# A change to a kernel

A Trainium2 kernel in Tile. Each change is traced through the code before it is run; then its result is given, and at the end why.

## The inputs

From the reference program:

~~~python
D_MODEL = 1024
BATCH = 1
SEQ = 256
DEPTH = 1
CHUNK = 64
MEM_LEN = 256
CONV_DIM = D_MODEL
CONV_WIDTH = 3
SB_HEADS = 16
SB_HEAD_DIM = 64
SB_DIM = SB_HEADS * SB_HEAD_DIM
SB_BLOCK = 128
X_HEADS = 4
X_HEAD_DIM = 256
X_DIM = X_HEADS * X_HEAD_DIM
N_BRANCH = 3
D_FF = 4 * D_MODEL
EPS = 1e-6
IN_SPLITS = [CONV_DIM, CONV_DIM, CONV_DIM, SB_DIM, SB_DIM, SB_DIM, X_DIM, N_BRANCH * D_MODEL]
IN_COLS = int(sum(IN_SPLITS))
DEPTH_2 = 2
FOX_HEADS = 8
FOX_HEAD_DIM = 64
FOX_WIDTH = FOX_HEADS * FOX_HEAD_DIM
RET_HEADS = 4
RET_HEAD_DIM = 128
RET_WIDTH = RET_HEADS * RET_HEAD_DIM
MIX_WIDTH = FOX_WIDTH + RET_WIDTH
IN_COLS_2 = 3 * FOX_WIDTH + FOX_HEADS + 4 * RET_WIDTH
D_FF_2 = 4 * D_MODEL
Q_BLOCK = 128
RET_CHUNK = 128
ROPE_BASE = 10000.0
LN_EPS = 1e-5
GN_EPS = 1e-5
DEEPNORM_ALPHA = (2 * DEPTH_2) ** 0.25
DEEPNORM_BETA = (8 * DEPTH_2) ** -0.25
_drawn_inputs = setup_inputs
def setup_inputs(seed=0):
    out = dict(first_inputs(seed))
    for name, value in second_inputs(seed + 1).items():
        if name != "x":
            out[name + "_2"] = value
    return out
def setup_inputs(seed=0):
    import zlib
    import numpy as np
    out = dict(_drawn_inputs(seed))
    spreads = {}
    factors = {'g_mix': 2.689,
     'g_mem': 8.0,
     'q_norm_g': 8.0,
     'k_norm_g': 8.0,
     'g_mlp': 3.034,
     'ret_gn_g_2': 8.0}
    for name, (base, spread) in spreads.items():
        noise = np.random.default_rng([zlib.crc32(name.encode()), seed]).standard_normal(out[name].shape)
        drawn = base * np.exp(spread * noise) if base else spread * noise
        out[name] = __import__('jax').numpy.asarray(drawn.astype(out[name].dtype))
    for name, factor in factors.items():
        out[name] = (out[name] * factor).astype(out[name].dtype)
    return out
~~~

## The kernel

This version passes the check below. Parts that the changes do not touch are left out, as marked.

~~~python
from contextlib import ExitStack
import numpy as np
import concourse.bass as bass
import concourse.tile as tile
from concourse import mybir
from concourse._compat import with_exitstack
F32 = mybir.dt.float32
F32R = mybir.dt.float32r
BF16 = mybir.dt.bfloat16
AF = mybir.ActivationFunctionType
ALU = mybir.AluOpType
AX = mybir.AxisListType
D = 1024
S = 256
DFF = 4096
NB = 5
RB = 5
WMAX = 2112
EPS = 1e-6
LN_EPS = 1e-5
ALPHA = 4.0 ** 0.25
EXPLN = "natural_log_exp_and_others"
SIGM = "sigmoid_and_others"
SILU = "silu_and_others"
# ... lines 25 to 65 left out
def build_plan():
    plan = []
    def wa(key, w, l, c0, n=256):
        plan.append((key, w, l, 0, 8, c0, n))
    def wb(key, w, l, c0, k0):
        plan.append((key, w, l, 128 * k0, 4, c0, 512))
    def mlp(tag, wu, wd, l):
        for n in range(2):
            for j in range(2):
                wb((tag, "up", n, j), wu, l, 512 * n, 4 * j)
        for g in range(2, 8):
            for c in (2 * g, 2 * g + 1):
                wa((tag, "up", c), wu, l, 256 * c)
            for n in range(2):
                wb((tag, "dn", g - 2, n), wd, l, 512 * n, 4 * (g - 2))
        for n in range(2):
            for g in (6, 7):
                wb((tag, "dn", g, n), wd, l, 512 * n, 4 * g)
# ... lines 84 to 86 left out
    for i in range(4):
# ... lines 88 to 91 left out
        wa(("cb", i), "w_in", 0, 1024 + 256 * i)
    def wbb(key, w, c0):
        for j in range(2):
            wb((*key, j), w, 0, c0, 4 * j)
# ... lines 96 to 103 left out
    for n in range(2):
        wbb(("gate", 2, n), "w_in", GT0 + 2048 + 512 * n)
    for n in range(2):
        wbb(("wy", 2, n), "w_x_out", 512 * n)
    for n in range(2):
        for j in range(2):
            wb(("wo", n, j), "w_out", 0, 512 * n, 4 * j)
    mlp("m0", "w_up", "w_down", 0)
    for l in range(2):
# ... lines 113 to 121 left out
        for j in range(2):
            wb((l, "rv", j), "w_in_2", l, RV0, 4 * j)
        for i in range(2):
            wa((l, "rg", i), "w_in_2", l, RG0 + 256 * i)
# ... lines 126 to 128 left out
        mlp(("ml", l), "w_ff1_2", "w_ff2_2", l)
    return plan
def pack_weights(inputs):
    plan = build_plan()
    flat = np.empty(sum(128 * k * n for _, _, _, _, k, _, n in plan), np.float32)
    o = 0
    for _, w, l, r0, k, c0, n in plan:
        for h in range(2):
            r = r0 + 64 * k * h
            m = 64 * k * n
            flat[o:o + m].reshape(128, k // 2, n)[:] = (
                inputs[w][l, r:r + 64 * k, c0:c0 + n].reshape(k // 2, 128, n).transpose(1, 0, 2))
            o += m
    return flat
class Stream:
    def __init__(self, nc, raw_pool, w_pool, flat):
        self.nc, self.raw_pool, self.w_pool, self.flat = nc, raw_pool, w_pool, flat
        self.plan = [(p[0], p[4], p[6]) for p in build_plan()]
        self.dma_i = self.split_i = self.used = self.freed = self.off = 0
        self.raws, self.tiles = {}, {}
        self.main = []
        self.extra = None
        self.extra_used = -1
    def lend(self, pool, last):
        self.extra = (pool, [p[0] for p in self.plan].index(last))
        self.extra_used = -1
    def slot(self, c):
        if self.extra is not None and c <= self.extra[1] and self.extra_used < self.freed:
            return 2
        return 1 if len(self.main) < NB or self.main[-NB] < self.freed else 0
    def room(self):
        c, h = divmod(self.split_i, 2)
        return c < len(self.plan) and (h == 1 or self.slot(c) > 0)
    def load(self, upto=RB):
        while self.dma_i < min(2 * len(self.plan), self.split_i + upto):
            _, k, n = self.plan[self.dma_i // 2]
            m = k * n // 2
            r = self.raw_pool.tile([128, WMAX // 2], F32, tag="raw", name="raw")[:, :m]
            self.nc.sync.dma_start(r, self.flat[self.off:self.off + 128 * m].rearrange("(p m) -> p m", p=128))
            self.off += 128 * m
            self.raws[self.dma_i] = r
            self.dma_i += 1
    def piece(self):
# ... lines 172 to 174 left out
        if h == 0:
# ... lines 176 to 180 left out
            self.tiles[c] = tuple(p.tile([128, WMAX], F32R, tag=t, name=t) for t in ("whi", "wlo"))
        hi, lo = (t[:, h * m:(h + 1) * m] for t in self.tiles[c])
        raw = self.raws.pop(self.split_i)
        nc.scalar.copy(hi, raw)
        nc.vector.tensor_tensor(lo, raw, hi.bitcast(F32), op=ALU.subtract)
        self.split_i += 1
        self.load()
    def pump(self, n):
        if self.split_i // 2 - self.used < 3:
            n += 1
        for _ in range(n):
            if self.room():
                self.piece()
    def get(self, key):
        c = self.used
        assert self.plan[c][0] == key, (self.plan[c][0], key)
        while self.split_i < 2 * (c + 1):
            assert self.room()
            self.piece()
        self.used += 1
        _, k, n = self.plan[c]
        return tuple(t[:, :k * n].rearrange("p (k n) -> p k n", n=n) for t in self.tiles.pop(c))
    def free(self, n=1):
        self.freed += n
@with_exitstack
def block_kernel(ctx: ExitStack, tc: tile.TileContext, a: dict, out: bass.AP, upto=None, dbg=None):
    nc = tc.nc
    ctx.enter_context(tc.manual_schedule())
    def pool(stack, name, bufs=1, side="left", space=None):
        kw = {} if space is None else {"space": space}
        return stack.enter_context(tc.tile_pool(name=name, bufs=bufs, side=side, reuse_waits="tile", **kw))
    kp = pool(ctx, "const")
    rp = pool(ctx, "raw", RB)
    wp = pool(ctx, "wts", NB)
    ap = pool(ctx, "act")
    accp = pool(ctx, "acc", 4, space=bass.MemoryType.PSUM)
    psum = ExitStack()
    ctx.push(psum)
    cur_ps = [None]
    sm = pool(ctx, "small", 4)
    def acc():
        return accp.tile([128, 512], F32, tag="acc", name="acc")
    def psum_mode(banks):
        psum.close()
        cur_ps[0] = (pool(psum, "aux", 4 // banks, space=bass.MemoryType.PSUM), banks)
    def aux():
        assert cur_ps[0][1] == 2
        return cur_ps[0][0].tile([128, 1024], F32, tag="aux", name="aux")
    def bank():
        assert cur_ps[0][1] == 1
        return cur_ps[0][0].tile([128, 512], F32, tag="bank", name="bank")
    psum_mode(2)
    W = Stream(nc, rp, wp, a["wpack"])
    sides = []
    def tick(n=1):
        for g in list(sides):
            if next(g, "end") == "end":
                sides.remove(g)
        W.pump(n)
    def start_side(g, now=True):
        if now:
            if next(g, "end") == "end":
                return
        sides.append(g)
    def finish(gens):
        while any(g in sides for g in gens):
            tick(0)
    def drain_sides():
        while sides:
            tick(0)
    cur_set = [None]
    def act_set(name):
        if cur_set[0] != name:
            nc.scalar.preload_act_table_set(name)
            cur_set[0] = name
    def tt(o, x, y, op):
        nc.vector.tensor_tensor(o, x, y, op=op)
    def stt(o, x, s, y, op0, op1):
        nc.vector.scalar_tensor_tensor(out=o, in0=x, scalar=s, in1=y, op0=op0, op1=op1)
    def split(hi, lo, src):
        nc.scalar.copy(hi, src)
        tt(lo, src, hi.bitcast(F32), ALU.subtract)
    def split_scaled(hi, lo, src, s):
        nc.scalar.mul(hi, src, s)
        stt(lo, src, s, hi.bitcast(F32), ALU.mult, ALU.subtract)
    def mm3(o, lh, ll, rh, rl, first, last):
        nc.tensor.matmul(o, lhsT=lh, rhs=rh, start=first, stop=False, skip_group_check=True)
        nc.tensor.matmul(o, lhsT=lh, rhs=rl, start=False, stop=False, skip_group_check=True)
        nc.tensor.matmul(o, lhsT=ll, rhs=rh, start=False, stop=last, skip_group_check=True)
    def heads(o, q, k):
        hs = [slice(64 * h, 64 * h + 64) for h in range(2)]
        for i, (a, b) in enumerate(((0, 0), (0, 1), (1, 0))):
            for h in range(2):
                nc.tensor.matmul(o[:, h, :], lhsT=q[a][hs[h]], rhs=k[b][hs[h]], start=i == 0, stop=i == 2,
                                 skip_group_check=True)
    def mm(o, l, r, first=True, last=True):
        nc.tensor.matmul(o, lhsT=l, rhs=r, start=first, stop=last, skip_group_check=True)
    def unit_a(o, w, nt, x):
        for k in range(8):
            ns = slice(nt * 128, nt * 128 + 128)
            mm3(o, w[0][:, k, ns], w[1][:, k, ns], x[0][:, k, :], x[1][:, k, :], k == 0, k == 7)
    def unit_b(o, w, t, x, k0=0, first=True, last=True):
        nk = w[0].shape[1]
        ts = slice(t * 128, t * 128 + 128)
        for k in range(nk):
            mm3(o, x[0][:, k0 + k, ts], x[1][:, k0 + k, ts], w[0][:, k, :], w[1][:, k, :],
                first and k == 0, last and k == nk - 1)
    def stream_a(key, x):
        w = W.get(key)
        p = acc()
        pv = p.rearrange("p (n t) -> p n t", n=2)
        unit_a(pv[:, 0, :], w, 0, x)
        tick()
        unit_a(pv[:, 1, :], w, 1, x)
        W.free()
        return pv
    def stream_b(key, x):
        p = [acc(), acc()]
        for j in range(2):
            w = W.get((*key, j))
            for t in range(2):
                unit_b(p[t], w, t, x, 4 * j, j == 0, j == 1)
                if t:
                    W.free()
                if not (j and t):
                    tick()
        return p
    xt = ap.tile([128, 2, D], F32, tag="tok8", name="x")
    act_set(EXPLN)
    st0 = ExitStack()
    ph0 = pool(st0, "ph0", side="right")
    xsrc = a["x"][0].rearrange("(t p) d -> p t d", p=128)
    for h in range(2):
        (nc.sync, nc.scalar)[h].dma_start(xt[:, 0, 512 * h:512 * h + 512], xsrc[:, 0, 512 * h:512 * h + 512])
    gmix = ph0.tile([128, D], F32, name="gmix")
    nc.sync.dma_start(gmix, a["g_mix"][0].partition_broadcast(128))
    ident = kp.tile([128, 128], F32, name="ident")
    nc.scalar.dma_start(ident, a["c1"][:, 0:128])
    W.load(2)
    nc.sync.dma_start(xt[:, 1, :], xsrc[:, 1, :])
    W.load()
    mh = kp.tile([128, 4], F32, name="mh")
    nc.gpsimd.memset(mh, -0.5)
    wz = ph0.tile([128, 512], BF16, name="wz")
    nc.vector.memset(wz, 0.0)
    warm = acc()
    for _ in range(13):
        nc.tensor.matmul(warm, lhsT=wz[:, 0:128], rhs=wz, start=True, stop=True)
    def rstd_of(o, ss, n, scale, eps):
        v = sm.tile([128, 4], F32, tag="v", name="v")
        nc.vector.tensor_scalar(v[:, :n], ss, scale, eps, op0=ALU.mult, op1=ALU.add)
        nc.gpsimd.tensor_tensor(o, v[:, :n], mh[:, :n], op=ALU.pow)
    def transposes(o, src, n):
        for k in range(n):
            nc.tensor.transpose(o[:, k * 128:(k + 1) * 128], src[:, k * 128:(k + 1) * 128], ident)
    def to_T(src, xT, t):
        ts = slice(t * 128, t * 128 + 128)
        for h in range(2):
            p = acc()
            transposes(p, src[:, 512 * h:512 * h + 512], 4)
            ks = slice(4 * h, 4 * h + 4)
            split(xT[0][:, ks, ts], xT[1][:, ks, ts], p.rearrange("p (k t) -> p k t", k=4))
    def rms_tok(src, gb, dst):
        ss = sm.tile([128, 1], F32, tag="ss", name="ss")
        rs = sm.tile([128, 1], F32, tag="rs", name="rs")
        nc.scalar.activation(dst, src, AF.Square, accum_out=ss)
        rstd_of(rs, ss, 1, 1.0 / D, EPS)
        stt(dst, src, rs, gb, ALU.mult, ALU.mult)
    def new_xT():
        return (ap.tile([128, 8, S], F32R, tag="xTh", name="xTh"), ap.tile([128, 8, S], F32R, tag="xTl", name="xTl"))
    hT = new_xT()
    ht = [ph0.tile([128, D], F32, name=f"ht{t}") for t in range(2)]
    ss = sm.tile([128, 2], F32, tag="ss2", name="ss2")
    rs = sm.tile([128, 1], F32, tag="rs", name="rs")
    for h in range(2):
        hs = slice(512 * h, 512 * h + 512)
        nc.scalar.activation(ht[0][:, hs], xt[:, 0, hs], AF.Square, accum_out=ss[:, h:h + 1])
    tt(ss[:, 0:1], ss[:, 0:1], ss[:, 1:2], ALU.add)
    rstd_of(rs, ss[:, 0:1], 1, 1.0 / D, EPS)
    for h in range(2):
        hs = slice(512 * h, 512 * h + 512)
        stt(ht[0][:, hs], xt[:, 0, hs], rs, gmix[:, hs], ALU.mult, ALU.mult)
    W.pump(0)
    to_T(ht[0], hT, 0)
    W.pump(0)
    def h_side():
        rms_tok(xt[:, 1, :], gmix, ht[1])
        yield
        yield
        to_T(ht[1], hT, 1)
        st0.close()
    start_side(h_side())
    yst = ExitStack()
    yp = pool(yst, "ycur")
    mp = pool(yst, "merged")
    def ycur(name):
        return (yp.tile([128, 8, S], F32R, tag="yh", name=name + "h", bufs=2),
                yp.tile([128, 8, S], F32R, tag="yl", name=name + "l", bufs=2))
    v = None
    for n in range(2):
        ws = [W.get(("sv", n, j)) for j in range(2)]
        pp = [acc(), acc()]
        for t, j in ((0, 0), (0, 1), (1, 0), (1, 1)) if n == 0 else ((0, 0), (1, 0), (0, 1), (1, 1)):
            unit_b(pp[t], ws[j], t, hT, 4 * j, j == 0, j == 1)
            if t == 1:
                W.free()
            tick()
            if j == 1:
                if v is None:
                    finish(sides)
                    v = ap.tile([128, 2, D], F32, tag="tok8", name="v")
                nc.scalar.copy(v[:, t, 512 * n:512 * n + 512], pp[t])
    st1 = ExitStack()
    sp = pool(st1, "sb", side="right")
    smask = sp.tile([128, 768], F32, name="smask")
    dmask = sp.tile([128, 128], F32, name="dmask")
    nc.gpsimd.dma_start(smask, a["c1"][:, 128:896])
    nc.gpsimd.dma_start(dmask, a["c1"][:, 896:1024])
    cw = sp.tile([128, 8, 3], F32, name="cw")
    nc.gpsimd.dma_start(cw, a["conv_w"])
    qs = tuple(sp.tile([128, 2, S], F32R, name=f"q{i}") for i in range(2))
    kb = tuple(sp.tile([128, 2, S], F32R, name=f"kb{i}") for i in range(2))
    u = sp.tile([128, 2, S + 2], F32, name="u")
    nc.vector.memset(u[:, :, 0:2], 0.0)
    yc = ycur("yc")
    osb = ycur("osb")
    def sb_pair(g, nt, delay, gap):
        for _ in range(delay):
            yield
        zz = aux().rearrange("p (h k) -> p h k", h=2)[:, :, 0:384]
        heads(zz[:, :, 0:256], [x[:, nt, 128:256] for x in qs], [x[:, nt, :] for x in kb])
        heads(zz[:, :, 256:384], [x[:, nt, 0:128] for x in qs], [x[:, nt, 0:128] for x in kb])
        e = sp.tile([128, 768], F32, tag="e", name="e")
        r = sp.tile([128, 768], F32, tag="r", name="r", bufs=2)
        e3, r3 = (x.rearrange("p (h k) -> p h k", h=2) for x in (e, r))
        act_set(EXPLN)
        nc.scalar.activation(e3, zz, AF.Abs)
        nc.scalar.activation(e, e, AF.Exp, scale=-1.0)
        nc.scalar.activation(e, e, AF.Ln, bias=1.0)
        stt(e3, zz, 0.0, e3, ALU.max, ALU.add)
        nc.vector.tensor_tensor_scan(r[:, ::-1], smask[:, ::-1], e[:, ::-1], 0.0, op0=ALU.mult, op1=ALU.add)
        tt(r3, zz, r3, ALU.subtract)
        yield
        act_set(EXPLN)
        nc.scalar.activation(r, r, AF.Exp)
        d = r3[:, :, 128:384].rearrange("p h (b k) -> p h b k", b=2)
        tt(d, d, dmask.unsqueeze(1).unsqueeze(1).to_broadcast([128, 2, 2, 128]), ALU.mult)
        for _ in range(gap):
            yield
# ... lines 430 to 434 left out
        pt = sp.tile([128, 2, 384], F32, tag="pt", name="pt")
        nc.scalar.copy(pt, p[:, 0:768].rearrange("p (h c) -> p h c", h=2))
        for _ in range(3):
            yield
        o = acc()
        pair = 2 * g + nt
        for h in range(2):
            c = (2 * pair + h) * 64
            oo = o[64 * h:64 * h + 64, 0:256]
            mm(oo, v[:, 0, c:c + 64], pt[:, h, 128:384], True, False)
            mm(oo[:, 128:256], v[:, 1, c:c + 64], pt[:, h, 0:128], False, True)
        split(osb[0][:, pair, :], osb[1][:, pair, :], o[:, 0:256])
    for i in range(4):
        p = stream_a(("sq", i), hT)
        split_scaled(qs[0], qs[1], p, 0.125)
        tick()
        p = stream_a(("sk", i), hT)
        split(kb[0], kb[1], p)
        tick()
        sides.append(sb_pair(i, 0, 2, 3))
        sides.append(sb_pair(i, 1, 6, 4))
        p = stream_a(("ch", i), hT)
        chs = sp.tile([128, 2, S], F32, tag="chs", name="chs")
        nc.scalar.copy(chs, p)
        tick()
        p = stream_a(("cc", i), hT)
        tt(u[:, :, 2:], p, chs, ALU.mult)
        cv = sp.tile([128, 2, S], F32, tag="cv", name="cv")
        for nt in range(2):
            ct = 2 * i + nt
            nc.vector.tensor_scalar(cv[:, nt, :], u[:, nt, 0:S], cw[:, ct, 0:1], None, op0=ALU.mult)
            stt(cv[:, nt, :], u[:, nt, 1:S + 1], cw[:, ct, 1:2], cv[:, nt, :], ALU.mult, ALU.add)
            stt(cv[:, nt, :], u[:, nt, 2:S + 2], cw[:, ct, 2:3], cv[:, nt, :], ALU.mult, ALU.add)
        tick()
        p = stream_a(("cb", i), hT)
        tt(cv, p, cv, ALU.mult)
        split(yc[0][:, 2 * i:2 * i + 2, :], yc[1][:, 2 * i:2 * i + 2, :], cv)
        tick()
    merged = mp.tile([128, 2, D], F32, name="merged")
    def gate(b, n, dst):
        p = stream_b(("gate", b, n), hT)
        act_set(SIGM)
        for t in range(2):
            nc.scalar.activation(dst[:, t, :], p[t], AF.Sigmoid)
        tick()
    gst = ExitStack()
    gp = pool(gst, "gate")
    for n in range(2):
        sg = gp.tile([128, 2, 512], F32, tag="sg", name="sg")
        gate(0, n, sg)
        p = stream_b(("wy", 0, n), yc)
        for t in range(2):
            tt(merged[:, t, 512 * n:512 * n + 512], p[t], sg[:, t, :], ALU.mult)
        tick()
    drain_sides()
    st1.close()
    st3 = ExitStack()
    mtp = pool(st3, "memld", side="right")
    memT = ycur("memT")
    def mem_side():
        gm = mtp.tile([128, D], F32, name="gmem")
        nc.sync.dma_start(gm, a["g_mem"][0].partition_broadcast(128))
        mt = [mtp.tile([128, D], F32, name=f"mem{t}") for t in range(2)]
        for t in range(2):
            nc.sync.dma_start(mt[t], a["mem"][0, t * 128:(t + 1) * 128, :])
        for _ in range(4):
            yield
        mn = [mtp.tile([128, D], F32, name=f"mn{t}") for t in range(2)]
        for t in range(2):
            rms_tok(mt[t], gm, mn[t])
            yield
        yield
        for t in range(2):
            to_T(mn[t], memT, t)
            yield
    start_side(mem_side())
    for n in range(2):
        ns = slice(512 * n, 512 * n + 512)
        sg = gp.tile([128, 2, 512], F32, tag="sg", name="sg")
        gate(1, n, sg)
        p = stream_b(("wy", 1, n), osb)
        for t in range(2):
            tt(sg[:, t, :], p[t], sg[:, t, :], ALU.mult)
            tt(merged[:, t, ns], merged[:, t, ns], sg[:, t, :], ALU.add)
        tick()
    drain_sides()
    st3.close()
    st2 = ExitStack()
    xp = pool(st2, "xattn", side="right")
    gq = xp.tile([128, S], F32, name="gq")
    gk = xp.tile([128, S], F32, name="gk")
    nc.gpsimd.dma_start(gq, a["q_norm_g"][0].partition_broadcast(128))
    nc.gpsimd.dma_start(gk, a["k_norm_g"][0].partition_broadcast(128))
    ox = ycur("ox")
    def qk_prep(p, g, tag):
        n = [xp.tile([128, 2, S], F32, tag="n" + tag, name="n" + tag, bufs=2) for _ in range(2)]
        ss = sm.tile([128, 4], F32, tag="xss", name="xss")
        rs = sm.tile([128, 4], F32, tag="xrs", name="xrs")
        at = [(t, c, slice(S * c, S * c + S)) for t in range(2) for c in range(2)]
        for i, (t, c, cs) in enumerate(at):
            nc.scalar.activation(n[c][:, t, :], p[t][:, cs], AF.Square, accum_out=ss[:, i:i + 1])
        rstd_of(rs, ss, 4, 1.0 / S, EPS)
        for i, (t, c, cs) in enumerate(at):
            stt(n[c][:, t, :], p[t][:, cs], rs[:, i:i + 1], g, ALU.mult, ALU.mult)
        return n
    def qk_T(n, tag):
        pT = aux()
        for d in range(2):
            for t in range(2):
                nc.tensor.transpose(pT[:, 256 * d + 128 * t:256 * d + 128 * t + 128], n[:, t, 128 * d:128 * d + 128], ident)
        r = tuple(xp.tile([128, 2, S], F32R, tag=f"T{tag}{i}", name=f"T{tag}{i}") for i in range(2))
        split(r[0], r[1], pT[:, 0:512].rearrange("p (d t) -> p d t", d=2))
        return r
    def x_head(h, box):
        c = h % 2
        yield
        yield
        while c and "s0" not in box:
            yield
        kT = qk_T(box["kn"][c], "k")
        while "qn" not in box:
            yield
        qn = box["qn"][c]
        yield
        if c == 0:
            yield
        qT = qk_T(qn, "q")
        yield
        s = aux()[:, 0:512].rearrange("p (q k) -> p q k", q=2)
        for q in range(2):
            qsl = slice(128 * q, 128 * q + 128)
            for d in range(2):
                mm3(s[:, q, :], qT[0][:, d, qsl], qT[1][:, d, qsl], kT[0][:, d, :], kT[1][:, d, :], d == 0, d == 1)
        box[f"s{c}"] = True
        mx = sm.tile([128, 2], F32, tag="mx", name="mx")
        nc.vector.tensor_reduce(mx, s, AX.X, ALU.max)
        nc.vector.tensor_scalar(mx, mx, -0.0625, None, op0=ALU.mult)
        yield
        e = xp.tile([128, 2, S], F32, tag="nk", name="e", bufs=2)
        su = sm.tile([128, 2], F32, tag="su", name="su")
        act_set(EXPLN)
        for q in range(2):
            nc.scalar.activation(e[:, q, :], s[:, q, :], AF.Exp, scale=0.0625, bias=mx[:, q:q + 1],
                                 accum_out=su[:, q:q + 1])
        nc.vector.reciprocal(su, su)
        for q in range(2):
            nc.vector.tensor_scalar(e[:, q, :], e[:, q, :], su[:, q:q + 1], None, op0=ALU.mult)
        yield
        yield
        pT = aux()
        for kk in range(2):
            for q in range(2):
                nc.tensor.transpose(pT[:, 256 * kk + 128 * q:256 * kk + 128 * q + 128], e[:, q, 128 * kk:128 * kk + 128], ident)
        P = tuple(xp.tile([128, 2, S], F32R, tag=f"P{i}", name=f"P{i}") for i in range(2))
        split(P[0], P[1], pT[:, 0:512].rearrange("p (d t) -> p d t", d=2))
        yield
        while "v" not in box:
            yield
        vv = [x[:, :, S * c:S * c + S] for x in box["v"]]
        o = aux()[:, 0:512].rearrange("p (d q) -> p d q", d=2)
        for d in range(2):
            ds = slice(128 * d, 128 * d + 128)
            for m in range(2):
                mm3(o[:, d, :], vv[0][:, m, ds], vv[1][:, m, ds], P[0][:, m, :], P[1][:, m, :], m == 0, m == 1)
        split(ox[0][:, 2 * h:2 * h + 2, :], ox[1][:, 2 * h:2 * h + 2, :], o)
    for h in range(2):
        box = {}
        p = stream_b(("xk", h), memT)
        box["kn"] = qk_prep(p, gk, "k")
        sides.extend(x_head(2 * h + c, box) for c in range(2))
        tick()
        p = stream_b(("xq", h), hT)
        box["qn"] = qk_prep(p, gq, "q")
        tick()
        p = stream_b(("xv", h), memT)
        vv = tuple(xp.tile([128, 2, 512], F32R, tag=f"v{i}", name=f"v{i}") for i in range(2))
        for t in range(2):
            split(vv[0][:, t, :], vv[1][:, t, :], p[t])
        box["v"] = vv
        tick()
    gst.close()
    g2 = pool(yst, "g2").tile([128, 2, D], F32, name="g2")
    for n in range(2):
        gate(2, n, g2[:, :, 512 * n:512 * n + 512])
    drain_sides()
    st2.close()
    st4 = ExitStack()
    np1 = pool(st4, "nrm1", side="right")
    x1 = ap.tile([128, 2, D], F32, tag="tok8", name="x1")
    for t in range(2):
        nc.sync.dma_start(x1[:, t, :], xsrc[:, t, :])
    gmlp = np1.tile([128, D], F32, name="gmlp")
    nc.sync.dma_start(gmlp, a["g_mlp"][0].partition_broadcast(128))
    mT = ycur("mT")
    def proj_quad(chunks, x, half, before=None, orders=((0, 1, 2, 3), (0, 1, 2, 3))):
        ws = [(W.get(key), n, j) for key, n, j in chunks]
        for t in range(2):
            pp = [bank(), bank()]
            seen = set()
            for i, c in enumerate(orders[t]):
                w, n, j = ws[c]
                if before is not None and i == 2 and t == 0:
                    before()
                unit_b(pp[n], w, t, x, 4 * j, n not in seen, n in seen)
                if t == 1:
                    W.free()
                if n in seen:
                    half(t, n, pp[n])
                seen.add(n)
                tick(1)
    def rms_half(t, n, bank, xtok, gb, dst, xT, cell):
        ns = slice(512 * n, 512 * n + 512)
        if n == 0:
            cell[t] = sm.tile([128, 2], F32, tag="ss2", name="ss2")
        tt(xtok[:, t, ns], bank, xtok[:, t, ns], ALU.add)
        nc.scalar.activation(dst[:, ns], xtok[:, t, ns], AF.Square, accum_out=cell[t][:, n:n + 1])
        if n == 1:
            ss = sm.tile([128, 1], F32, tag="ss", name="ss")
            rs = sm.tile([128, 1], F32, tag="rs", name="rs")
            tt(ss, cell[t][:, 0:1], cell[t][:, 1:2], ALU.add)
            rstd_of(rs, ss, 1, 1.0 / D, EPS)
            stt(dst, xtok[:, t, :], rs, gb, ALU.mult, ALU.mult)
            sides.append(late_T(dst, xT, t))
    def late_T(src, xT, t):
        for _ in range(3):
            yield
        to_T(src, xT, t)
    def merge_half(t, n, bank):
        ns = slice(512 * n, 512 * n + 512)
        tt(g2[:, t, ns], bank, g2[:, t, ns], ALU.mult)
        tt(merged[:, t, ns], merged[:, t, ns], g2[:, t, ns], ALU.add)
        sides.append(late_half(t, n))
    def late_half(t, n):
        yield
        p = acc()
        transposes(p, merged[:, t, 512 * n:512 * n + 512], 4)
        ks, ts = slice(4 * n, 4 * n + 4), slice(128 * t, 128 * t + 128)
        split(mT[0][:, ks, ts], mT[1][:, ks, ts], p.rearrange("p (k t) -> p k t", k=4))
    h2T = new_xT()
    h2 = [np1.tile([128, D], F32, name=f"h2_{t}") for t in range(2)]
    cell = {}
    psum_mode(1)
    proj_quad([(("wy", 2, n, j), n, j) for n in range(2) for j in range(2)], ox, merge_half)
    finish(sides)
    proj_quad([(("wo", n, j), n, j) for n in range(2) for j in range(2)], mT,
              lambda t, n, bank: rms_half(t, n, bank, x1, gmlp, h2[t], h2T, cell))
    yst.close()
    def mlp(tag, xT, half, on_start):
        st = ExitStack()
        tmp = lambda: hp.tile([128, D], F32, tag="r", name="r", bufs=2)
        hp = pool(st, "mlp" + str(tag))
        W.lend(pool(st, "wts" + str(tag)), (tag, "dn", 7, 1))
        hid = {}
        def new_hid(g):
            hid[g] = tuple(hp.tile([128, 4, S], F32R, tag=f"hid{i}", name=f"hid{i}", bufs=3) for i in range(2))
        def relu2(dst, src):
            nc.scalar.activation(dst, src, AF.Relu)
            nc.scalar.activation(dst, dst, AF.Square)
        def tok_side(t, r):
            yield
            yield
            yield
            ts = slice(t * 128, t * 128 + 128)
            for g in range(2):
                p = acc()
                transposes(p, r[:, 512 * g:512 * g + 512], 4)
                split(hid[g][0][:, :, ts], hid[g][1][:, :, ts], p.rearrange("p (k t) -> p k t", k=4))
        ws = [(n, j, W.get((tag, "up", n, j))) for n in range(2) for j in range(2)]
        new_hid(0)
        new_hid(1)
        for t in range(2):
            p = [bank(), bank()]
            r = hp.tile([128, D], F32, tag="r", name="r", bufs=2)
            for n, j, w in ws:
                unit_b(p[n], w, t, xT, 4 * j, j == 0, j == 1)
                if t == 1:
                    W.free()
                if j:
                    relu2(r[:, 512 * n:512 * n + 512], p[n])
                    if n:
                        sides.append(tok_side(t, r))
                tick(1)
            if t == 0:
                on_start(st)
        pd = None
        def down(g, n, t, w):
            unit_b(pd[t][n], w, t, hid[g], 0, g == 0, g == 7)
        for g in range(2, 8):
            new_hid(g)
            for cc in range(2):
                p = stream_a((tag, "up", 2 * g + cc), xT)
                r = hp.tile([128, D], F32, tag="r", name="r", bufs=2)
                rv = r[:, 0:512].rearrange("p (n t) -> p n t", n=2)
                relu2(rv, p)
                split(hid[g][0][:, 2 * cc:2 * cc + 2, :], hid[g][1][:, 2 * cc:2 * cc + 2, :], rv)
                tick()
            if pd is None:
                pd = [[bank(), bank()] for _ in range(2)]
            for n in range(2):
                w = W.get((tag, "dn", g - 2, n))
                for t in range(2):
                    down(g - 2, n, t, w)
                    if t == 1:
                        W.free()
                    tick()
        ws = [(W.get((tag, "dn", g, n)), g, n) for n in range(2) for g in (6, 7)]
        for t in range(2):
            for w, g, n in ws:
                down(g, n, t, w)
                if t == 1:
                    W.free()
                if g == 7:
                    half(t, n, pd[t][n], tmp)
                tick(1)
        W.extra = None
        st.close()
    x2T = [None]
    def res_half(t, n, bank, tmp):
        if x2T[0] is None:
            x2T[0] = new_xT()
        ns = slice(512 * n, 512 * n + 512)
        tt(x1[:, t, ns], bank, x1[:, t, ns], ALU.add)
        if n == 1:
            sides.append(late_T(x1[:, t, :], x2T[0], t))
    b2 = ExitStack()
    selst = ExitStack()
    c2s = {}
    def open_b2(st):
        st4.close()
        cp = pool(b2, "c2", side="right")
        for nm, sh, dt in (("cst", [128, C2W], F32), ("sel", [128, 8, 128], F32R), ("chl", [128, S], F32R),
                           ("gnp", [128, 2, 4], F32)):
            c2s[nm] = cp.tile(sh, dt, name=nm)
        selr = pool(selst, "selr", side="right").tile([128, 8, 128], F32, name="selr")
        nc.gpsimd.dma_start(selr, a["sel"])
        nc.gpsimd.dma_start(c2s["cst"], a["c2"])
        nc.gpsimd.dma_start(c2s["gnp"], a["ret_gn_g_2"])
        nc.vector.memset(c2s["chl"].bitcast(F32), 0.0)
        sides.append(sel_side(selr))
    def sel_side(selr):
        for _ in range(6):
            yield
        nc.scalar.copy(c2s["sel"], selr)
        selst.close()
    mlp("m0", h2T, res_half, open_b2)
    if upto == 1:
        drain_sides()
        for t in range(2):
            nc.sync.dma_start(out[0, t * 128:(t + 1) * 128, :], x1[:, t, :])
        b2.close()
        return
    sel, chl, gnp = c2s["sel"], c2s["chl"], c2s["gnp"]
    def cc_(n):
        return c2s["cst"][:, C2[n][0]:C2[n][1]]
    def ln_half(t, n, bank, xtok, gb, bb, xT, cell, tmp, fin=None):
        ns = slice(512 * n, 512 * n + 512)
        if n == 0:
            cell[t] = sm.tile([128, 2], F32, tag="lsum", name="lsum")
        nc.vector.scalar_tensor_tensor(out=xtok[:, t, ns], in0=xtok[:, t, ns], scalar=ALPHA, in1=bank, op0=ALU.mult,
                                       op1=ALU.add, accum_out=cell[t][:, n:n + 1])
        if n == 0:
            return
        nm = sm.tile([128, 1], F32, tag="nm", name="nm")
        ss = sm.tile([128, 1], F32, tag="ss", name="ss")
        rs = sm.tile([128, 1], F32, tag="rs", name="rs")
        nc.vector.tensor_scalar(nm, cell[t][:, 0:1], cell[t][:, 1:2], -1.0 / D, op0=ALU.add, op1=ALU.mult)
        sq, z = tmp(), tmp()
        nc.scalar.activation(sq, xtok[:, t, :], AF.Square, bias=nm, accum_out=ss)
        stt(z, xtok[:, t, :], nm, gb, ALU.add, ALU.mult)
        rstd_of(rs, ss, 1, 1.0 / D, LN_EPS)
        for h in range(2):
            hs = slice(512 * h, 512 * h + 512)
            stt(xtok[:, t, hs], z[:, hs], rs, bb[:, hs], ALU.mult, ALU.add)
            if fin is not None:
                fin(t, hs)
        if fin is None:
            sides.append(late_T(xtok[:, t, :], xT, t))
    xtok = x1
    xT = x2T[0]
    for l in range(2):
        st = ExitStack()
        p2 = pool(st, f"mix{l}")
        def T(shape, dt, tag, bufs=1):
            return p2.tile(shape, dt, tag=tag, name=tag, bufs=bufs)
# ... lines 819 to 823 left out
        fy = T([128, 2, 8], F32, "fy")
        def rotary(dst, src, t):
            nh = src.shape[1] // 128
            x4 = src.rearrange("p (h c d) -> p h c d", h=nh, c=2)
            cos = cc_("cos")[:, 64 * t:64 * t + 64]
            sin = cc_("sin")[:, 128 * t:128 * t + 128].rearrange("p (c d) -> p c d", c=2)
            tmp = T([128, 512], F32, "on", 2)[:, 0:128 * nh]
            d4 = dst.rearrange("p (h c d) -> p h c d", h=nh, c=2)
            t4 = tmp.rearrange("p (h c d) -> p h c d", h=nh, c=2)
            tt(d4, x4, cos.unsqueeze(1).unsqueeze(1).to_broadcast([128, nh, 2, 64]), ALU.mult)
            tt(t4, x4[:, :, ::-1, :], sin.unsqueeze(1).to_broadcast([128, nh, 2, 64]), ALU.mult)
            tt(dst, dst, tmp, ALU.add)
        ws = [W.get((l, "frq", 0)), W.get((l, "frq", 1)), W.get((l, "rk", 0)), W.get((l, "rk", 1))]
        for t in range(2):
            pk = bank()
            for i in range(2):
                p = bank()
                unit_b(p[:, 0:264 - 8 * i], ws[i], t, xT)
                if t:
                    W.free()
                if i == 0:
                    tt(fy[:, t, :], p[:, 0:8], bf, ALU.add)
                rotary(qr[:, t, 256 * i:256 * i + 256], p[:, 8 - 8 * i:264 - 8 * i], t)
                tick(1)
            unit_b(pk, ws[2], t, xT, 0, True, False)
            if t:
                W.free()
            tick(1)
            unit_b(pk, ws[3], t, xT, 4, False, True)
            if t:
                W.free()
            rotary(kr[:, t, :], pk, t)
            tick(1)
        psum_mode(2)
        kz = T([128, 4, 128], F32, "kz")
        tt(kz, kr[:, 0, :].rearrange("p (h d) -> p h d", h=4),
           cc_("zeta").unsqueeze(2).to_broadcast([128, 4, 128]), ALU.mult)
        fa = T([128, 2, 8], F32, "fa")
        act_set(EXPLN)
        nc.scalar.activation(fa, fy, AF.Abs)
        nc.scalar.activation(fa, fa, AF.Exp, scale=-1.0)
        nc.scalar.activation(fa, fa, AF.Ln, bias=1.0)
        stt(fa, fy, 0.0, fa, ALU.min, ALU.subtract)
        def csum_side():
            yield
            yield
            p = acc()
            mm(p[0:8, 0:256], fa[:, 0, :], cc_("tri"), True, False)
            mm(p[0:8, 128:256], fa[:, 1, :], cc_("tri")[:, 0:128], False, True)
            for r in (0, 64):
                nc.scalar.copy(chl[r:r + 8, :], p[0:8, 0:256])
                tt(chl[r + 32:r + 40, :], p[0:8, 0:256], chl[0:8, :].bitcast(F32), ALU.subtract)
        rqT = T([128, 4, S], F32, "rqT")
        rkT = T([128, 4, S], F32, "rkT")
        qx = T([128, 4, 128], F32, "qx")
        inr = T([128, 2, 512], F32, "inr")
        def ret_qk_side():
            yield
            yield
            for src, dst in ((kr, rkT), (qr, rqT)):
                for t in range(2):
                    p = acc()
                    transposes(p, src[:, t, :], 4)
                    pv = p.rearrange("p (h t) -> p h t", h=4)
                    nc.scalar.copy(dst[:, :, 128 * t:128 * t + 128], pv)
                    if t and src is qr:
                        tt(qx, pv, cc_("xi").rearrange("p (h t) -> p h t", h=4), ALU.mult)
                    yield
            for t in range(2):
                p = acc()
                ts = slice(128 * t, 128 * t + 128)
                for h in range(4):
                    mm(p[:, 128 * h:128 * h + 128], rkT[:, h, ts], rqT[:, h, ts])
                tt(inr[:, t, :], p, cc_("dec"), ALU.mult)
                yield
        sides.append(csum_side())
        sides.append(ret_qk_side())
        fst = ExitStack()
        fp = pool(fst, f"fox{l}", side="right")
        fqs = tuple(fp.tile([128, 2, S], F32R, name=f"fq{i}") for i in range(2))
        fkb = tuple(fp.tile([128, 2, S], F32R, name=f"fk{i}") for i in range(2))
        fv = [None]
        fox = []
        def fox_pair(g, nt, z_at, e_at, t_at, pv_at):
# ... lines 908 to 920 left out
            mx = sm.tile([128, 4], F32, tag="fmx", name="fmx")
# ... lines 922 to 927 left out
            e = fp.tile([128, 2, 384], F32, tag="fe", name="fe")
            su = sm.tile([128, 4], F32, tag="fsu", name="fsu")
# ... lines 930 to 944 left out
            pt = fp.tile([128, 2, 384], F32, tag="fpt", name="fpt", bufs=2)
# ... lines 946 to 956 left out
        for i in range(2):
# ... lines 958 to 965 left out
            sides.extend(fox[-2:])
        def val(key, dst):
            pp = [acc(), acc()]
            for j in range(2):
                w = W.get((l, key, j))
                for t in range(2):
                    unit_b(pp[t], w, t, xT, 4 * j, j == 0, j == 1)
                    if t:
                        W.free()
                    if j:
                        nc.scalar.copy(dst[:, t, :], pp[t])
                    tick()
        fv[0] = T([128, 2, 512], F32, "ta")
        val("fv", fv[0])
        rv = T([128, 2, 512], F32, "tb")
        val("rv", rv)
        onT = T([128, 4, S], F32, "rqT")
        def ret_side():
# ... lines 984 to 998 left out
            for t in range(2):
                p = ps[t]
                bst = sm.tile([128, 4, 6], F32, tag="gst", name="gst")
                mv = sm.tile([128, 4, 2], F32, tag="gmv", name="gmv")
                rs = sm.tile([128, 4], F32, tag="grs", name="grs")
# ... lines 1004 to 1044 left out
        def mix_half(t, n, bank):
            if nT[0] is None:
                nT[0] = new_xT()
            ln_half(t, n, bank, xtok, gb, bb, nT[0], cellm,
                    lambda: lp.tile([128, D], F32, tag="tmp", name="tmp", bufs=2))
# ... lines 1050 to 1054 left out
        gb = lp.tile([128, D], F32, name="gb")
        bb = lp.tile([128, D], F32, name="bb")
# ... lines 1057 to 1062 left out
        def on_start(s2):
            q = pool(s2, f"lnp{l}")
            gb2[0] = q.tile([128, D], F32, name="gb2")
            gb2[1] = q.tile([128, D], F32, name="bb2")
            nc.gpsimd.dma_start(gb2[0], a["ln2_g_2"][l].partition_broadcast(128))
            nc.gpsimd.dma_start(gb2[1], a["ln2_b_2"][l].partition_broadcast(128))
        nT2 = [None]
        def mlp_half(t, n, bank, tmp):
            if lastl:
                ln_half(t, n, bank, xtok, gb2[0], gb2[1], None, cellf, tmp,
                        lambda t, hs: nc.sync.dma_start(out[0, t * 128:(t + 1) * 128, hs], xtok[:, t, hs]))
                return
            if nT2[0] is None:
                nT2[0] = new_xT()
            ln_half(t, n, bank, xtok, gb2[0], gb2[1], nT2[0], cellf, tmp)
# ... lines 1078 to 1080 left out
        xT = nT2[0]
    drain_sides()
    b2.close()
_SMALL = ["x", "mem", "g_mix", "g_mem", "q_norm_g", "k_norm_g", "g_mlp", "ln1_g_2", "ln1_b_2", "ln2_g_2", "ln2_b_2",
          "b_forget_2"]
def lay_out(inputs):
    inputs = {n: np.asarray(v) for n, v in inputs.items()}
    arrays = {n: np.ascontiguousarray(inputs[n]) for n in _SMALL}
    arrays["conv_w"] = np.ascontiguousarray(inputs["conv_w"][0].reshape(3, 8, 128).transpose(2, 1, 0))
    arrays["ret_gn_g_2"] = np.ascontiguousarray(inputs["ret_gn_g_2"].transpose(2, 0, 1))
    arrays["c1"], arrays["c2"], arrays["sel"] = make_consts()
    arrays["wpack"] = pack_weights(inputs)
    return arrays
def kernel(**inputs):
# ... lines 1095 to 1098 left out
    for name, arr in lay_out(inputs).items():
        arrays[f"in_{name}_dram"] = arr
        args[name] = nc.dram_tensor(f"in_{name}_dram", arr.shape, mybir.dt.from_np(arr.dtype), kind="ExternalInput").ap()
    out = nc.dram_tensor("out_0_dram", (1, S, D), F32, kind="ExternalOutput").ap()
# ... lines 1103 to 1107 left out
~~~

## The check

Each version is built for the chip and then run in the instruction-level simulator with its race detector on. The run must end, and the outputs must be finite and agree with the reference within bounds. A version can fail by a data race, a semaphore race, a deadlock, NaN or inf, wrong values, a read of memory that it has not written, or a refusal by the build. The simulator fills memory that was never written with NaN and refuses most reads of bytes that still belong to an earlier tile. Tile gives a tile its slot at its first write; tiles of one tag take their slots in the order in which the code first writes them, while other ready work may be reordered; a deadlock over slots is found when the kernel is built.

## Change 1, to the kernel above

~~~diff
--- before.py
+++ after.py
@@ -285,6 +285,23 @@
         for k in range(nk):
             mm3(o, x[0][:, k0 + k, ts], x[1][:, k0 + k, ts], w[0][:, k, :], w[1][:, k, :],
                 first and k == 0, last and k == nk - 1)
+    def stream_w(key, x, evict):
+        w = W.get(key)
+        for nt in range(2):
+            p = acc()
+            ns = slice(nt * 128, nt * 128 + 128)
+            for k in range(8):
+                wide = lambda: mm(p.rearrange("p (s t) -> p s t", s=2), w[0][:, k, ns], x[2][:, k], k == 0, k == 7)
+                if k < 7:
+                    wide()
+                mm(p[:, 0:S], w[1][:, k, ns], x[0][:, k, :], False, False)
+                if k == 7:
+                    wide()
+            if nt:
+                W.free()
+            evict(nt, p.rearrange("p (s t) -> p t s", s=2))
+            if not nt:
+                tick()
     def stream_a(key, x):
         w = W.get(key)
         p = acc()
@@ -294,7 +311,7 @@
         unit_a(pv[:, 1, :], w, 1, x)
         W.free()
         return pv
-    def stream_b(key, x):
+    def stream_b(key, x, evict=None):
         p = [acc(), acc()]
         for j in range(2):
             w = W.get((*key, j))
@@ -302,6 +319,8 @@
                 unit_b(p[t], w, t, x, 4 * j, j == 0, j == 1)
                 if t:
                     W.free()
+                if j and evict is not None:
+                    evict(t, p[t])
                 if not (j and t):
                     tick()
         return p
@@ -347,7 +366,8 @@
         rstd_of(rs, ss, 1, 1.0 / D, EPS)
         stt(dst, src, rs, gb, ALU.mult, ALU.mult)
     def new_xT():
-        return (ap.tile([128, 8, S], F32R, tag="xTh", name="xTh"), ap.tile([128, 8, S], F32R, tag="xTl", name="xTl"))
+        xT = ap.tile([128, 8, 2, S], F32R, tag="xT", name="xT")
+        return xT[:, :, 0, :], xT[:, :, 1, :], xT
     hT = new_xT()
     ht = [ph0.tile([128, D], F32, name=f"ht{t}") for t in range(2)]
     ss = sm.tile([128, 2], F32, tag="ss2", name="ss2")
@@ -472,19 +492,18 @@
         tick()
     merged = mp.tile([128, 2, D], F32, name="merged")
     def gate(b, n, dst):
-        p = stream_b(("gate", b, n), hT)
-        act_set(SIGM)
-        for t in range(2):
-            nc.scalar.activation(dst[:, t, :], p[t], AF.Sigmoid)
+        def evict(t, p):
+            act_set(SIGM)
+            nc.scalar.activation(dst[:, t, :], p, AF.Sigmoid)
+        stream_b(("gate", b, n), hT, evict)
         tick()
     gst = ExitStack()
     gp = pool(gst, "gate")
     for n in range(2):
         sg = gp.tile([128, 2, 512], F32, tag="sg", name="sg")
         gate(0, n, sg)
-        p = stream_b(("wy", 0, n), yc)
-        for t in range(2):
-            tt(merged[:, t, 512 * n:512 * n + 512], p[t], sg[:, t, :], ALU.mult)
+        stream_b(("wy", 0, n), yc,
+                 lambda t, p: tt(merged[:, t, 512 * n:512 * n + 512], p, sg[:, t, :], ALU.mult))
         tick()
     drain_sides()
     st1.close()
@@ -512,10 +531,10 @@
         ns = slice(512 * n, 512 * n + 512)
         sg = gp.tile([128, 2, 512], F32, tag="sg", name="sg")
         gate(1, n, sg)
-        p = stream_b(("wy", 1, n), osb)
-        for t in range(2):
-            tt(sg[:, t, :], p[t], sg[:, t, :], ALU.mult)
+        def evict(t, p):
+            tt(sg[:, t, :], p, sg[:, t, :], ALU.mult)
             tt(merged[:, t, ns], merged[:, t, ns], sg[:, t, :], ALU.add)
+        stream_b(("wy", 1, n), osb, evict)
         tick()
     drain_sides()
     st3.close()
@@ -560,6 +579,7 @@
             yield
         qT = qk_T(qn, "q")
         yield
+        yield
         s = aux()[:, 0:512].rearrange("p (q k) -> p q k", q=2)
         for q in range(2):
             qsl = slice(128 * q, 128 * q + 128)
@@ -590,6 +610,7 @@
         yield
         while "v" not in box:
             yield
+        yield
         vv = [x[:, :, S * c:S * c + S] for x in box["v"]]
         o = aux()[:, 0:512].rearrange("p (d q) -> p d q", d=2)
         for d in range(2):
@@ -675,9 +696,8 @@
     cell = {}
     psum_mode(1)
     proj_quad([(("wy", 2, n, j), n, j) for n in range(2) for j in range(2)], ox, merge_half)
-    finish(sides)
     proj_quad([(("wo", n, j), n, j) for n in range(2) for j in range(2)], mT,
-              lambda t, n, bank: rms_half(t, n, bank, x1, gmlp, h2[t], h2T, cell))
+              lambda t, n, bank: rms_half(t, n, bank, x1, gmlp, h2[t], h2T, cell), lambda: finish(list(sides)))
     yst.close()
     def mlp(tag, xT, half, on_start):
         st = ExitStack()
@@ -722,10 +742,11 @@
         for g in range(2, 8):
             new_hid(g)
             for cc in range(2):
-                p = stream_a((tag, "up", 2 * g + cc), xT)
                 r = hp.tile([128, D], F32, tag="r", name="r", bufs=2)
                 rv = r[:, 0:512].rearrange("p (n t) -> p n t", n=2)
-                relu2(rv, p)
+                stream_w((tag, "up", 2 * g + cc), xT,
+                         lambda nt, h: nc.vector.tensor_reduce(rv[:, nt, :], h, AX.X, ALU.add))
+                relu2(rv, rv)
                 split(hid[g][0][:, 2 * cc:2 * cc + 2, :], hid[g][1][:, 2 * cc:2 * cc + 2, :], rv)
                 tick()
             if pd is None:
~~~

### Trace

1. The hunks in diff order:
   - `stream_w` is new: one `acc` bank [128,512] per `nt`, a 512-column matmul plus a 256-column one per k, then `evict`.
   - `stream_b` gains `evict`, called after the last unit of each t.
   - `new_xT`: tags `xTh` and `xTl` become one tag `xT` of [128,8,2,256], returned as two views and the whole.
   - `gate` and the two `wy` loops evict from inside `stream_b`.
   - `x_head` gets one more `yield` before `s = aux()` and one before `vv`/`o`.
   - `finish(sides)` moves into the `wo` quad as its `before`.
   - The mlp up loop uses `stream_w`; `r` is now first written by `evict`.

2. `stream_w` arithmetic. At k=0 `wide()` has start=True: it clears the bank's bits and writes all 512 columns with whi·[xhi|xlo]. Then `mm(p[:, 0:S], w[1]..., False, False)` adds wlo·xhi to columns 0–255. For k=7 the narrow one comes first and `wide()` stops the group. The output is 2 KiB, one bank, and K=128. The lambda `wide` is called inside its own trip, so k is current. The bank holds all three products of `mm3`, and reducing `p t s` over s adds the two halves into [128,256]. VectorE has a single PSUM input there, and writes SBUF. Legal and equal in value.

3. `new_xT`. 8·2·256·4 = 16 KiB per partition replaces 8+8 KiB. `x[2][:, k]` is [128,2,256], and `x[0][:, k, :]` still indexes the hi view. `stream_w` is printed only for the mlp's `xT`, and the printed producers `h2T`, `x2T`, `nT` and `nT2` all come from `new_xT`. `to_T` writes both views before use. The `ycur` pairs never reach `stream_w`. Closed.

4. Evicting inside `stream_b`. For t=0, the evict follows `unit_b(p[0], ..., j == 1)`, the group's last. A side run in the tick may call `act_set(EXPLN)`; does t=1 then use the wrong table? `act_set(SIGM)` stands in each evict, so it is reloaded. `sg` is fully written by `gate` before `wy` reads it.

5. `x_head`: do the added yields move a tile past another of its tag? Tag `nk` has bufs=2 and serves both `kn` (two tiles in `qk_prep(p, gk, "k")`) and `e` (`tag="nk", name="e", bufs=2`). Ticks must be counted. `stream_b` ticks 3 times (not at j=1,t=1), and a tick follows it. For h=0: after `sides.extend`, T1; xq gives T2–T4, then `qn` is set, T5; xv gives T6–T8, `v` is set, T9. For h=1: xk gives T10–T12, then `qk_prep` writes two new `nk` tiles, the generators are appended, and T13 follows.

6. Before the change, c=0: T1 and T2 yield, T3 `kT`, T4 waits, T5 takes `qn`, T6 yields, T7 `qT`, T8 `s` and `s0`, T9 `e`, T11 P, T12 `o`. c=1 leaves its `s0` loop in T8 and does `kT`; T9 `qT`, T10 `s`, T11 `e`, T13 transposes of `e`. First-write order in `nk`: kn0, kn1, e0 (T9), e1 (T11), then kn0', kn1' after T12. kn1' needs e1's slot, whose reader is the T13 PE transposes, later in the code. Does that lock? The transposes need only e1, already written, and an `aux` slot whose old users were evicted earlier; they do not need kn1'. So PE can go ahead and release the slot. No cycle.

7. After the change, c=0: T7 `qT`, T8 the new yield, T9 `s` and `s0`, T10 `e0`, T11 yield, T12 transposes of e0 and P, T13 the second new yield, T14 `o`. c=1: T9 `kT` (the list runs c=0 first, so `s0` is set), T10 `qT`, T11 new yield, T12 `s`, T13 `e1`, T14 yield, T15 transposes of e1, T16 yield, T17 `o`. So e1 has moved from T11 to T13, past `qk_prep` of h=1.

8. Slots of `nk`, A and B: kn0=A, kn1=B. e0 at T10 takes A (kn0 last read in T3). After T12, kn0' takes B (kn1 last read in T9) and kn1' takes A (e0 last read by the T12 transposes). e1's first write, the `Exp` in T13, now needs kn0' or kn1' released. Readers of kn0': `qk_T(box["kn"][c], "k")` of h=1, c=0, which starts at T13, yields in T13 and T14, and does `kT` in T15. kn1' is read later still, behind that box's `s0`.

9. Can that T15 `kT` run ahead of e1, as PE did in step 6? The side list is [c1 of h=0, c0', c1'] in T15. c1 first does `pT = aux()` and `nc.tensor.transpose(..., e[:, q, ...], ident)`; c0' only then does its own `pT = aux()` inside `qk_T`. Both are tag `aux`, whose tiles are first written in code order. The earlier `pT` has as its first write a transpose of e1. So:
   - e1's `Exp` waits for kn0' to be released;
   - kn0' is released by the `kT` transposes of c0';
   - those write an `aux` tile that must come after the `pT` of e1;
   - that `pT` waits for e1.

   The cycle closes. Reordering other ready work does not open it, since the tag order itself holds it, and nothing else frees a `nk` slot: kn1' is read after `s0` of h=1, later than kn0'. The left-out lines do not touch this tag or these ticks; `W.pump` in a tick issues weight pieces only.

10. Correction check on tick counts: are other sides present that could shift this? `drain_sides()` runs just before `st3.close()`, so the list is empty on entry. `W.get` does not tick. The count stands.

11. Remaining places. P of c=1 at T15 follows `o` of c=0 at T14, fine. `wo` quad: i=0 and i=1 read mT for t=0, both quarters produced by `late_half(0, n)` during the previous quad; t=1 is finished before i=2, by `late_half(1, 1)` in the tick after i=0. The four `W.get` calls come after the four earlier frees, with NB=5: room.

12. mlp `r`, bufs=2: for g=2, cc=1 the first reduce may take the slot of r(t=1), while `tok_side(1, r)` transposes it only in the tick just after. Those PE transposes need r(t=1), already written, and `acc` slots: the second one reuses the bank of cc=0's first p, evicted before. They do not wait on the reduce, so PE releases the slot as in step 6. No cycle here.

13. Weighing: the arithmetic of `stream_w`, the merged `xT` and the evictions hold. The extra yield before `s` puts e1 behind the next head pair's kn tiles in a two-slot tag, and the cycle through `nk` and `aux` exists on every schedule. The forecast is a slot deadlock found when the kernel is built.

Verdict before the run: it deadlocks (chance of passing: 6 in 100).

### Result

The version deadlocked.

~~~text
DeadlockException: Deadlock detected!
Tile e_3008 (needed by I-3010, InstActivation from kernel.py::597) is waiting for a slot of tag 'nk' of pool 'xattn' (bufs=2); all of that tag's slots are held by nk_2993, nk_2994.
Tile raw_3019 (needed by I-3020, InstDMACopy from kernel.py::167) is waiting for a slot of tag 'raw' (without tag= or offset=, a tile's tag is its name) of pool 'raw' (bufs=5); all of that tag's slots are held by raw_2836, raw_2885, raw_2920, raw_2938, raw_2979.
If the tiles on a line above must be live at the same time, raise bufs= for their tag or give some of them another tag.
  line 1124, in kernel: with tile.TileContext(nc) as tc:
~~~

## Trying a fix

Steps 7 to 9 found this fault: e_3008, the exponential at kernel.py::597, waits on tag 'nk', whose two slots nk_2993 and nk_2994 are the next pair's kn tiles. The yield before `s` must go. A third slot would cost scarce SBUF; the line for raw_3019 likely only follows.

~~~diff
--- before.py
+++ after.py
@@ -580,5 +580,4 @@
         qT = qk_T(qn, "q")
         yield
-        yield
         s = aux()[:, 0:512].rearrange("p (q k) -> p q k", q=2)
         for q in range(2):
~~~

With h=0, `e` of c=1 is again first written in tick 11, before the `qk_prep` after tick 12, and its transposes follow in tick 13. The kept yield moves `o` of c=0 to tick 13, still ahead of the second head's `P`; `aux` order stays open, since both slots were evicted earlier. No space is added. The remaining risk is a hidden fault in the later evictions, the moved `finish` or the `r` tiles. Chance of passing: 82 in 100.

The patched version passed the check.

The run confirms that removing this `yield` cures the deadlock and that the rest builds and passes; it was not run on a chip. The patch gives up the extra tick between `qT` and `s`. "The yield before `s` must go" is too strong: by recount, keeping it only for `c == 0` puts the second head's `e` in tick 12, still before `qk_prep`; that is untested. The SBUF cost of a third slot was not tested either.

## Why change 1 failed

The deciding rule is Tile's: tiles of one tag are first written in the order of the code, and a slot passes on only when its holder's last reader is done. Before the change, the second head's `e` was written before the next `qk_prep`. One tile of that pair then waited for the transposes of `e` in tick 13, but those needed nothing from the pair. The patched version restores that order.

On a chip. The build stops while the instructions are being ordered, so no program exists and nothing reaches a chip.

The trace in hindsight. Steps 7 to 9 decided it and hold. Step 9's remark that the left-out lines do not touch the tag, and that `W.pump` issues only weight pieces, rested partly on the unprinted part of `piece`; nothing in the message contradicts it. Which physical slot each tile took is not shown.

The patched version keeps every other edit, so the places weighed in steps 11 and 12 are harmless under the check, as those steps held. No run tested them one by one.

To carry over. When a `yield` is added to a generator whose tile shares a small tag with tiles the main loop writes, recount the ticks and compare the first-write order in that tag. Then check whether the new slot holders can be read without first waiting, through another shared tag or in any other way, for the tile that waits.
